# A change to a kernel

A Trainium2 kernel in raw Bass. Each change is traced through the code before it is run; then its result is given, and at the end why.

## The inputs

From the reference program:

~~~python
D_MODEL = 1024
BATCH = 1
SEQ = 256
DEPTH = 2
DEC_BATCH = 8
DEC_SEQ = 4
PAST_LEN = 2048
PAGE_SIZE = 128
N_A_LAYERS = (DEPTH + 1) // 2
N_B_LAYERS = DEPTH // 2
N_VRES = max(N_B_LAYERS - 1, 0)
CHUNK = 128
A_WIDTH = 2 * D_MODEL
A_GROUPS = 8
A_GROUP_DIM = A_WIDTH // A_GROUPS
HEAD_DIM = 64
N_HEADS = D_MODEL // HEAD_DIM
LORA_W = 64
LORA_A = 64
LORA_V = 32
LORA_G = 160
D_FF = 2816
N_EXPERTS = 8
TOP_K = 2
RMS_EPS = 1e-6
LN_EPS = 1e-5
GN_EPS = 64e-5
kernel_name = "gmlp_chunk_rwkv7_hybrid_step"
~~~

The reference program's inputs, by name, type and shape:

~~~text
x_prompt: float32 [1, 256, 1024]
x_sample: float32 [8, 4, 1024]
state_shift: float32 [1, 8, 1024]
state_wkv: float32 [1, 8, 16, 64, 64]
norm_mix_g: float32 [2, 1024]
norm_ffn_g: float32 [2, 1024]
norm_out_g: float32 [1024]
a_w_in: float32 [1, 1024, 4096]
a_b_in: float32 [1, 4096]
a_ln_g: float32 [1, 2048]
a_ln_b: float32 [1, 2048]
a_w_s: float32 [1, 8, 128, 128]
a_b_s: float32 [1, 8, 128]
a_w_out: float32 [1, 2048, 1024]
b_mu: float32 [1, 6, 1024]
b_w_rkv: float32 [1, 3, 1024, 1024]
b_w0: float32 [1, 1024]
b_w1: float32 [1, 1024, 64]
b_w2: float32 [1, 64, 1024]
b_a0: float32 [1, 1024]
b_a1: float32 [1, 1024, 64]
b_a2: float32 [1, 64, 1024]
b_v0: float32 [0, 1024]
b_v1: float32 [0, 1024, 32]
b_v2: float32 [0, 32, 1024]
b_g1: float32 [1, 1024, 160]
b_g2: float32 [1, 160, 1024]
b_k_k: float32 [1, 1024]
b_k_a: float32 [1, 1024]
b_r_k: float32 [1, 16, 64]
b_lnx_g: float32 [1, 1024]
b_lnx_b: float32 [1, 1024]
b_w_out: float32 [1, 1024, 1024]
f_w_gate: float32 [1, 1024, 2816]
f_w_up: float32 [1, 1024, 2816]
f_w_down: float32 [1, 2816, 1024]
m_router: float32 [1, 1024, 8]
m_w_gate: float32 [1, 8, 1024, 2816]
m_w_up: float32 [1, 8, 1024, 2816]
m_w_down: float32 [1, 8, 2816, 1024]
~~~

## The kernel

This version passes the check below. Parts that the changes do not touch are left out, as marked.

~~~python
from contextlib import ExitStack
import concourse.bass as bass
from concourse import mybir
ALU = mybir.AluOpType
ACT = mybir.ActivationFunctionType
AX_X = mybir.AxisListType.X
F32 = mybir.dt.float32
F32R = mybir.dt.float32r
I32 = mybir.dt.int32
U32 = mybir.dt.uint32
P = 128
D, DC = 1024, 8
NP_, NB, NS = 256, 8, 4
SMP = NB * NS
T = NP_ + SMP
TILES = ((0, 128), (128, 128), (256, 32))
AW, AC = 2048, 16
G = 8
FF, FC = 2816, 22
H, HD = 16, 64
LW, LG = 64, 160
E_, CAP = 8, 96
CH = 64
RMS_EPS, LN_EPS, GN_EPS = 1e-6, 1e-5, 64e-5
DECAY = 0.6065306597126334
LEVELS = (1, 2, 4, 8, 16, 32)
SLOT = 2048
RING = 4
MRING = 11
ARENA = 49328
HRING = 3
EPIECES = 33
def trunk_kernel(nc, a, out):
    with ExitStack() as ctx:
        def sb(name, shape, dt=F32):
            return ctx.enter_context(nc.sbuf_tensor(name, shape, dt))
        def sem(name):
            return ctx.enter_context(nc.semaphore(name))
        banks = [ctx.enter_context(nc.psum_tensor(f"bank{i}", [P, 512], F32)) for i in range(8)]
        xT = sb("xT", [P, DC, T])
        vec = sb("vec", [P, 256])
        vecrows = sb("vecrows", [P, 2, P])
        omka = sb("omka", [P, DC])
# ... lines 44 to 48 left out
        rinv = sb("rinv", [P, T])
        with nc.sbuf_tensor("arena", [P, ARENA], F32) as arena:
            pass
        ering = sb("ering", [P, MRING, SLOT])
        wH = sb("wH", [P, HRING, SLOT], F32R)
        wL = sb("wL", [P, HRING, SLOT], F32R)
        xgH, xgL = [sb(name, [P, DC, CAP], F32R) for name in ("xgH", "xgL")]
        hH, hL = [sb(name, [P, FC, CAP], F32R) for name in ("hH", "hL")]
        emem = sb("emem", [P, 8752])
        def view(off, n, pattern=None, parts=P, mem=None, **kw):
            v = (arena if mem is None else mem)[0:parts, off:off + n]
            return v.rearrange(pattern, **kw) if pattern else v
        def tokens(off, chunks=DC):
            return view(off, chunks * T, "p (c t) -> p c t", c=chunks)
        def slot(i, pattern, parts=P, n=SLOT, off=0, **kw):
            return view(i * SLOT + off, n, pattern, parts=parts, **kw)
        B = [RING * SLOT + DC * T * k for k in range(10)]
        TOK = B[9] + DC * T
        CHN = TOK + 9 * D
        VEC_ROWS = [("norm_mix_g", 16), ("norm_ffn_g", 16), ("norm_out_g", 8), ("a_b_in", 32),
                    ("b_mu", 48), ("b_w0", 8), ("b_a0", 8), ("b_k_k", 8), ("b_k_a", 8), ("b_r_k", 8),
                    ("b_lnx_g", 8), ("b_lnx_b", 8), ("state_shift", 64)]
        col, at = {}, 0
# ... lines 72 to 74 left out
        VEC_N = at
        def vcol(name, c):
            return vec[:, col[name] + c:col[name] + c + 1]
        hT = tokens(B[0])
# ... lines 79 to 89 left out
        lnst = view(CHN + 2 * G * P + G * SMP, 3 * 4 * 6, "p (i q s) -> p i q s", i=3, q=4)
        lnmv = view(CHN + 2 * G * P + G * SMP + 72, 6, "p (i s) -> p i s", i=3)
        lnrs = view(CHN + 2 * G * P + G * SMP + 78, 6, "p (i s) -> p i s", i=3)
        hF = tokens(B[3], FC)
        sgF = view(B[1], 4 * T, "p (b t) -> p b t", b=4)
        xxT, m0T, m1T = tokens(B[1]), tokens(B[2]), tokens(B[3])
        mixbuf = (m0T, m1T)
        QR = view(B[4], 2 * DC * T, "p (c r t) -> p c r t", c=DC, r=2)
        kT, vfT, aT, dT = tokens(B[6]), tokens(B[7]), tokens(B[8]), tokens(B[9])
        kkT = tokens(B[1])
        t1T = tokens(B[0])
# ... lines 101 to 106 left out
        MS = view(B[0], 8 * 512, "p (h m t) -> p h m t", h=8, m=4)
        XX = view(B[0] + 4096, 8 * 256, "p (h x t) -> p h x t", h=8, x=2)
        KL, KA, BL, BA = range(4)
# ... lines 110 to 140 left out
        def eview(off, n, pattern=None, parts=P, **kw):
            return view(off, n, pattern, parts=parts, mem=emem, **kw)
# ... lines 143 to 148 left out
        GT = eview(4672, T, parts=CAP)
# ... lines 150 to 152 left out
        rbase = 256
        def rt3(k, dt=F32):
            v_ = eview(rbase + 32 * k, 27, "p (i e) -> p i e", i=3)
            return v_ if dt is F32 else v_.bitcast(dt)
        logit, top, topi, topf = rt3(0), rt3(1), rt3(2, U32), rt3(3)
        oh1, gate, chosen, place, wts = rt3(4), rt3(5), rt3(6), rt3(7), rt3(8)
        most = eview(rbase + 300, 2)
        most_i = eview(rbase + 302, 1).bitcast(I32)
        S = {}
        for name in """const pool_order vec_in x_in ws_in wsS_in router_in vec_ready vec_tr tr_ready xt_ready sq_ready
            norm_sum rms_ready rinv_ready h_ready omka_ready ws_tr ws_copied ws_masked z_ready gelu_done
            v_tr v_evac v_aggr v_std v_rstd v_norm mix_ready mix_add mix_done ao_ready ffg_ready ffu_ready
            sg_ready hf_ready fd_ready masks memz last_cols last_tr last_rows shift_out xx_ready mx_ready
            lo1_ready lo1_done lo2_ready lo2_done kvr_ready kvr_done kk_raw kk_sq kn_ready kn_root kk_chain
            rk_ready rb_ready bon_ready scan_ready pc_ready tk_tr tk_act tk_dve sc_ready ms_ready xt0_ready
            xt_tr x0_ready t1_ready t1_done x_ready x_done w1_ready w1_done u_ready u_done s_ready s_scaled
            s_done y_ready y_done st_tr st_row st_out nat_in q_vx q_ux q_out gn_mean gn_yc gn_sq gn_var
            gn_root g_ready yg_ready wo_ready r_const r_logit r_chain r_exp r_e r_sel r_pos r_most r_gate
            h_tr h_act h_dve e_sx e_xg e_xga e_xgd e_piece e_hi e_lo e_sg e_he e_htr e_hh e_hl e_sgx e_gtr e_ya e_yd
            e_gt e_sc e_xt o_iota chunkv_out y_out q_pe q_act q_dve exp_ready scaled rows_in gn_chain""".split():
            S[name] = sem(name)
        landed = [sem(f"landed{i}") for i in range(RING)]
        eland = [sem(f"expert_landed{i}") for i in range(MRING)]
        pieces = []
        def piece(loads, sem_name, value):
            pieces.append((loads, sem_name, value))
        w_in = a["a_w_in"][0].rearrange("(k p) n -> p k n", p=P)
# ... lines 180 to 188 left out
        w_u = a["f_w_up"][0].rearrange("(k p) n -> p k n", p=P)
        for q in range(11):
            for w, name in ((w_g, "ffg_ready"), (w_u, "ffu_ready")):
                piece([(lambda s: slot(s, "p (k n) -> p k n", k=DC), w[:, :, 256 * q:256 * q + 256])],
                      name, 2 * q + 2)
        w_d = a["f_w_down"][0].rearrange("(k p) n -> p k n", p=P)
        for c in range(DC):
            for hf in range(2):
                piece([(lambda s: slot(s, "p (k n) -> p k n", k=11, n=11 * P),
                        w_d[:, 11 * hf:11 * hf + 11, P * c:P * c + P])], "fd_ready", 2 * c + hf + 1)
        piece([(lambda s: slot(s, "p (k n) -> p k n", n=512, k=DC), a["b_w1"][0].rearrange("(k p) n -> p k n", p=P)),
               (lambda s: slot(s, "p (k n) -> p k n", n=512, off=512, k=DC),
                a["b_a1"][0].rearrange("(k p) n -> p k n", p=P))], "lo1_ready", 2)
# ... lines 202 to 216 left out
        sums, arrival = [0] * RING, []
        for n, (loads, _, _) in enumerate(pieces):
            sums[n % RING] += 16 * len(loads)
            arrival.append(sums[n % RING])
        A_IN, A_OUT, F_GU, F_D = 0, 16, 24, 46
        def norm_pe(k, sq):
            for c in range(DC):
                nc.tensor.wait_ge(S["sq_ready"], DC * k + c + 1)
                mm = nc.tensor.matmul(banks[6][:, 0:T], ones[:, :], sq[:, c, :],
                                      start=(c == 0), stop=(c == DC - 1))
            mm.then_inc(S["norm_sum"], 1)
        def norm_act(k, sq):
            for c in range(DC):
                nc.scalar.wait_ge(S["xt_ready"], DC * k + c + 1)
                nc.scalar.activation(sq[:, c, :], xT[:, c, :], ACT.Square).then_inc(S["sq_ready"], 1)
            nc.scalar.wait_ge(S["norm_sum"], k + 1)
            nc.scalar.activation(rt[:, :], banks[6][:, 0:T], ACT.Sqrt, bias=eps[:, 0:1],
                                 scale=1.0 / D).then_inc(S["rms_ready"], 1)
        def norm_dve(k, gain, dst):
            nc.vector.wait_ge(S["rms_ready"], k + 1)
            nc.vector.reciprocal(rinv[:, :], rt[:, :]).then_inc(S["rinv_ready"], 1)
            nc.vector.wait_ge(S["rinv_ready"], k + 1)
            for c in range(DC):
                nc.vector.scalar_tensor_tensor(
                    out=dst[:, c, :], in0=xT[:, c, :], scalar=vec[:, gain + c:gain + c + 1],
                    in1=rinv[:, :], op0=ALU.mult, op1=ALU.mult).then_inc(S["h_ready"], 1)
# ... lines 243 to 246 left out
        def gap():
            if q_at[0] < len(q_steps):
                steps.append(q_steps[q_at[0]])
                q_at[0] += 1
# ... lines 251 to 273 left out
        def expert_load(sp, e, i, used=None):
            dst = ering[:, i % MRING, :].rearrange("p (k n) -> p k n", k=DC if i < 22 else 2)
            if i < 22:
                w = a["m_w_up" if i % 2 else "m_w_gate"][0, e].rearrange("(k p) n -> p k n", p=P)
                src = w[:, :, 256 * (i // 2):256 * (i // 2) + 256]
            else:
                src = a["m_w_down"][0].rearrange("e (r k p) n -> (e r) p k n", k=2, p=P)[e * 11 + (i - 22)]
            if used is not None:
                sp.wait_ge(S["e_lo"], used)
            sp.dma_start(dst, src).then_inc(eland[i % MRING], 16)
        Q_PE = ("q_score", "q_score", "q_s0t", "q_xtr", "q_qs", "q_t1", "q_xt2", "q_w1r", "q_u", "q_y", "q_st", "q_otr")
        Q_ACT = ("q_s0", "q_s0", "q_x", "q_w1t", "q_t1c", "q_w1", "q_uc", "q_yc", "q_oc", "q_oc")
        Q_DVE = ("q_ms", "q_ms", "q_xt0", "q_xt0", "q_xt2c", "q_stm", "q_stm", "q_send")
        def q_wait(eng, what, p, nth=0):
            for name, order in (("q_pe", Q_PE), ("q_act", Q_ACT), ("q_dve", Q_DVE)):
                if what in order:
                    eng.wait_ge(S[name], len(order) * p + order.index(what) + nth + 1)
        def hrows(h2):
            return slice(64 * h2, 64 * h2 + 64)
        def bc(ap, axis, shape):
            return ap.unsqueeze(axis).to_broadcast(shape)
# ... lines 295 to 300 left out
            def stream(lo, hi):
                for n in range(lo, hi):
                    if n >= RING:
                        _, name, value = pieces[n - RING]
                        sp.wait_ge(S[name], value)
                    for dst, src in pieces[n][0]:
                        sp.dma_start(dst(n % RING), src).then_inc(landed[n % RING], 16)
# ... lines 308 to 367 left out
            def step(ins):
                count[0] += 1
                ins.then_inc(S["pool_order"], 1)
                pool.wait_ge(S["pool_order"], count[0])
# ... lines 372 to 458 left out
        def _(act):
# ... lines 460 to 479 left out
            act.dma_start(router, a["m_router"][0].rearrange("(k p) e -> p k e", p=P)).then_inc(S["router_in"], 16)
            act.wait_ge(S["const"], 7)
            norm_act(0, tokens(B[2]))
            for g_ in range(32):
                act.wait_ge(S["z_ready"], g_ + 1)
                c = (g_ + 16) % 32
                dst = uT[:, c, :] if c < 16 else vT[:, c - 16, :]
                nc.scalar.activation(dst, banks[g_ % 4][:, 0:T], ACT.Gelu,
                                     bias=vcol("a_b_in", c)).then_inc(S["gelu_done"], 1)
                if g_ == 20:
                    act.wait_ge(S["v_aggr"], 3)
                    for i, (_, n) in enumerate(TILES):
                        nc.scalar.activation(lnrs[0:n, i, 0:1], lnmv[0:n, i, 1:2], ACT.Sqrt,
                                             bias=eps[0:n, 1:2]).then_inc(S["v_std"], 1)
            norm_act(1, tokens(B[2]))
            for q in range(11):
                for j in range(2):
                    n = 2 * q + j
                    act.wait_ge(S["ffg_ready"], n + 1)
                    if n >= 4:
                        act.wait_ge(S["hf_ready"], n - 3)
                    nc.scalar.activation(sgF[:, n % 4, :], banks[j][:, 0:T], ACT.Silu).then_inc(S["sg_ready"], 1)
            norm_act(2, tokens(B[2]))
            s_ = nc.scalar
            for hf in range(2):
                act.wait_ge(S["last_tr"], hf + 1)
                s_.activation(shrow[:, 512 * hf:512 * hf + 512], banks[4 + hf][0:1 + NB, :], ACT.Copy) \
                    .then_inc(S["last_rows"], 1)
            act.wait_ge(S["lo1_ready"], 1)
            s_.activation(lw1, banks[0][0:LW, 0:T], ACT.Tanh).then_inc(S["lo1_done"], 1)
            act.wait_ge(S["lo1_ready"], 2)
            s_.activation(la1, banks[1][0:LW, 0:T], ACT.Copy).then_inc(S["lo1_done"], 1)
            act.wait_ge(S["lo1_ready"], 3)
            s_.activation(lg1[:, 0, :], banks[2][:, 0:T], ACT.Sigmoid).then_inc(S["lo1_done"], 1)
# ... lines 514 to 635 left out
            def e_w_high(n, i):
                j = i % EPIECES
                act.wait_ge(eland[j % MRING], (n + i // EPIECES) * 48 + 16 * (j // MRING + 1))
                if not (isinstance(n, int) and EPIECES * n + i < HRING):
                    act.wait_ge(S["e_piece"], n * EPIECES + (i - HRING + 1))
                s_.activation(wH[:, j % HRING, :], ering[:, j % MRING, :], ACT.Copy).then_inc(S["e_hi"], 1)
            def e_x_high(n):
                for q in range(2):
                    act.wait_ge(S["e_xg"], 2 * n + (q + 1))
                    s_.activation(xgH[:, 4 * q:4 * q + 4, :], banks[6 + q][:, 0:4 * CAP].rearrange("p (c s) -> p c s", c=4),
                                  ACT.Copy).then_inc(S["e_xga"], 1)
            def e_prologue(n):
                e_w_high(n, 0)
                e_x_high(n)
                e_w_high(n, 1)
            def e_result(n):
                act.wait_ge(S["e_piece"], (n + 1) * EPIECES)
                s_.activation(yS[:, 0:512], banks[4][0:CAP, :], ACT.Copy).then_inc(S["e_ya"], 1)
            def e_gates(n):
                act.wait_ge(S["e_gtr"], n + 1)
                s_.activation(GT, banks[4][0:CAP, 0:T], ACT.Copy).then_inc(S["e_gt"], 1)
# ... lines 657 to 694 left out
            for c in range(DC):
                act.wait_ge(S["e_xt"], DC * (E_ - 1) + c + 1)
                s_.activation(sq[:, c, :], xT[:, c, :], ACT.Square).then_inc(S["sq_ready"], 1)
            act.wait_ge(S["norm_sum"], 5)
            s_.activation(rt[:, :], banks[0][:, 0:T], ACT.Sqrt, bias=eps[:, 0:1], scale=1.0 / D).then_inc(S["rms_ready"], 1)
            for n in range(0, 6, 2):
                act.wait_ge(S["h_tr"], 6 + n + 1)
# ... lines 702 to 705 left out
        @block.vector
        def _(dve):
            v = nc.vector
            v_tr = S["vec_tr"]
            dve.wait_ge(v_tr, 1)
            v.tensor_copy(vec[:, 0:VEC_N], banks[7][:, 0:VEC_N]).then_inc(S["vec_ready"], 1)
            for c in range(DC):
                dve.wait_ge(S["tr_ready"], c + 1)
                v.tensor_copy(xT[:, c, :], banks[c % 2][:, 0:T]).then_inc(S["xt_ready"], 1)
            for hf in range(2):
                dve.wait_ge(S["ws_tr"], hf + 1)
                v.tensor_copy(wsT[:, 4 * hf:4 * hf + 4, :], banks[4 + hf][:, :].rearrange("p (g t) -> p g t", g=4)) \
                    .then_inc(S["ws_copied"], 1)
            dve.wait_ge(S["vec_ready"], 1)
            v.tensor_scalar(omka[:, :], vec[:, col["b_k_a"]:col["b_k_a"] + DC], -1.0, 1.0, ALU.mult, ALU.add) \
                .then_inc(S["omka_ready"], 1)
            norm_dve(0, col["norm_mix_g"], hT)
            tb = (4, 5, 7)
            for q in range(4):
                dve.wait_ge(S["v_tr"], q + 1)
                for i, (_, n) in enumerate(TILES):
                    v.tensor_copy(vtok[0:n, i, 512 * q:512 * q + 512], banks[tb[i]][0:n, :])
# ... lines 728 to 732 left out
            for i, (_, n) in enumerate(TILES):
                v.reciprocal(lnrs[0:n, i, 1:2], lnrs[0:n, i, 0:1]).then_inc(S["v_rstd"], 1)
            dve.wait_ge(S["rows_in"], 16 * (4 + NB))
            for i, (_, n) in enumerate(TILES):
# ... lines 737 to 742 left out
            for c in range(AC):
# ... lines 744 to 746 left out
                if c:
                    dve.wait_ge(S["mix_add"], c)
                    v.tensor_tensor(vT[:, c - 1, :], mixT[:, (c - 1) % 8, :], uT[:, c - 1, :], ALU.mult) \
                        .then_inc(S["mix_done"], 1)
            dve.wait_ge(S["mix_add"], AC)
            v.tensor_tensor(vT[:, AC - 1, :], mixT[:, 7, :], uT[:, AC - 1, :], ALU.mult).then_inc(S["mix_done"], 1)
            for c in range(DC):
                dve.wait_ge(S["ao_ready"], c + 1)
                v.tensor_tensor(xT[:, c, :], banks[c % 4][:, 0:T], xT[:, c, :], ALU.add).then_inc(S["xt_ready"], 1)
            norm_dve(1, col["norm_ffn_g"], hT)
            for q in range(11):
                for j in range(2):
                    n = 2 * q + j
                    dve.wait_ge(S["ffu_ready"], n + 1)
                    dve.wait_ge(S["sg_ready"], n + 1)
                    v.tensor_tensor(hF[:, n, :], banks[2 + j][:, 0:T], sgF[:, n % 4, :], ALU.mult) \
                        .then_inc(S["hf_ready"], 1)
            for c in range(DC):
                dve.wait_ge(S["fd_ready"], 2 * c + 2)
                v.tensor_tensor(xT[:, c, :], banks[c % 4][:, 0:T], xT[:, c, :], ALU.add).then_inc(S["xt_ready"], 1)
            norm_dve(2, col["norm_mix_g"] + 8, hT)
            dve.wait_ge(S["h_ready"], 3 * DC)
            dve.wait_ge(S["mix_done"], AC)
            hs = hT[:, :, NP_:T].rearrange("p c (b s) -> p c b s", s=NS)
            xs = xxT[:, :, NP_:T].rearrange("p c (b s) -> p c b s", s=NS)
            v.tensor_copy(lastc[:, :, 0:1], hT[:, :, NP_ - 1:NP_]).then_inc(S["last_cols"], 1)
            v.tensor_copy(lastc[:, :, 1:1 + NB], hs[:, :, :, NS - 1]).then_inc(S["last_cols"], 1)
            v.tensor_tensor(xxT[:, :, 1:NP_], hT[:, :, 0:NP_ - 1], hT[:, :, 1:NP_], ALU.subtract).then_inc(S["xx_ready"], 1)
            v.tensor_scalar(xxT[:, :, 0:1], hT[:, :, 0:1], -1.0, None, ALU.mult).then_inc(S["xx_ready"], 1)
            v.tensor_tensor(xs[:, :, :, 1:NS], hs[:, :, :, 0:NS - 1], hs[:, :, :, 1:NS], ALU.subtract) \
                .then_inc(S["xx_ready"], 1)
            shift = vec[:, col["state_shift"]:col["state_shift"] + 64].rearrange("p (b c) -> p c b", c=DC)
            v.tensor_tensor(xs[:, :, :, 0], shift, hs[:, :, :, 0], ALU.subtract).then_inc(S["xx_ready"], 1)
            dve.wait_ge(S["xx_ready"], 4)
            free_after = (None, None, ("lo1_ready", 1), ("lo1_ready", 2), ("lo1_ready", 3), ("kvr_ready", 8))
# ... lines 782 to 793 left out
                v.tensor_scalar(t1T[:, c, :], aT[:, c, :], vcol("b_k_a", c), omka[:, c:c + 1], ALU.mult, ALU.add) \
# ... lines 795 to 822 left out
            v.tensor_tensor(QR[:, :, 1, :], QR[:, :, 1, :], rkT, ALU.mult).then_inc(S["scaled"], 1)
# ... lines 824 to 826 left out
            v.tensor_tensor(QR[:, :, 0, :], QR[:, :, 0, :], dT, ALU.mult).then_inc(S["scaled"], 1)
            dve.wait_ge(S["exp_ready"], 3)
            v.tensor_tensor(kT, kT, t1T, ALU.mult).then_inc(S["scaled"], 1)
            v.tensor_tensor(aT, aT, t1T, ALU.mult).then_inc(S["scaled"], 1)
# ... lines 831 to 842 left out
            for st in steps:
# ... lines 844 to 892 left out
                    v.tensor_copy(XXq[:, :, 1, :], bc(ident[0:SMP, 0:SMP], 1, [SMP, 2, SMP])).then_inc(S["q_dve"], 1)
# ... lines 894 to 902 left out
                elif k == "q_st":
# ... lines 904 to 907 left out
                    for h2 in range(2):
                        hr, hc = hrows(h2), slice(64 * h2, 64 * h2 + 64)
                        v.tensor_tensor(Send[hr], S0bd[hr, :, hc], bc(pc[hr, p, 4:12], 2, [64, NB, 64]), ALU.mult) \
                            .then_inc(S["q_dve"], 1)
                    q_wait(dve, "q_st", p)
                    q_wait(dve, "q_stm", p, 1)
                    v.tensor_tensor(Send, banks[7][:, :].rearrange("p (b i) -> p b i", b=NB), Send, ALU.add) \
                        .then_inc(S["q_dve"], 1)
            for c in range(DC):
                dve.wait_ge(S["gn_mean"], c + 1)
                v.scalar_tensor_tensor(out=yT[:, c, :], in0=banks[2 + c % 2][:, 0:T], scalar=-1.0 / HD, in1=yT[:, c, :],
                                       op0=ALU.mult, op1=ALU.add).then_inc(S["gn_yc"], 1)
            for c in range(DC):
                dve.wait_ge(S["gn_root"], c + 1)
                v.reciprocal(t1T[:, c, :], t1T[:, c, :]).then_inc(S["gn_chain"], 1)
                dve.wait_ge(S["gn_chain"], 3 * c + 1)
                v.scalar_tensor_tensor(out=yT[:, c, :], in0=yT[:, c, :], scalar=vcol("b_lnx_g", c), in1=t1T[:, c, :],
                                       op0=ALU.mult, op1=ALU.mult).then_inc(S["gn_chain"], 1)
                dve.wait_ge(S["gn_chain"], 3 * c + 2)
                v.scalar_tensor_tensor(out=yT[:, c, :], in0=yT[:, c, :], scalar=vcol("b_lnx_b", c), in1=bonT[:, c, :],
                                       op0=ALU.add, op1=ALU.add).then_inc(S["gn_chain"], 1)
                dve.wait_ge(S["gn_chain"], 3 * c + 3)
                dve.wait_ge(S["g_ready"], c + 1)
                v.tensor_tensor(yT[:, c, :], banks[6 + c % 2][:, 0:T], yT[:, c, :], ALU.mult).then_inc(S["yg_ready"], 1)
            for c in range(DC):
                dve.wait_ge(S["wo_ready"], c + 1)
                v.tensor_tensor(xT[:, c, :], banks[c % 4][:, 0:T], xT[:, c, :], ALU.add).then_inc(S["xt_ready"], 1)
            norm_dve(3, col["norm_ffn_g"] + 8, tokens(B[8]))
            chain = [0]
            def link(ins):
                chain[0] += 1
                ins.then_inc(S["r_chain"], 1)
                dve.wait_ge(S["r_chain"], chain[0])
            dve.wait_ge(S["r_const"], 4)
            for i, (_, n) in enumerate(TILES):
                dve.wait_ge(S["r_logit"], 3)
                link(v.tensor_copy(logit[0:n, i, 0:8], banks[i // 2][0:n, 8 * i:8 * i + 8]))
                link(v.max(out=top[0:n, i, 0:8], in_=logit[0:n, i, 0:8]))
                v.tensor_tensor(wts[0:n, i, 0:1], top[0:n, i, 1:2], top[0:n, i, 0:1], ALU.subtract).then_inc(S["r_e"], 1)
                link(v.max_index(out=topi[0:n, i, 0:8], in_max=top[0:n, i, 0:8], in_values=logit[0:n, i, 0:8]))
                link(v.tensor_copy(topf[0:n, i, 0:2], topi[0:n, i, 0:2]))
# ... lines 949 to 962 left out
            def e_slots(e):
                for i, (_, n) in enumerate(TILES):
                    v.tensor_scalar(Sx[0:n, i, :], slots_i[0:n, :], place[0:n, i, bass.ds(e, 1)],
                                    chosen[0:n, i, bass.ds(e, 1)], ALU.is_equal, ALU.mult).then_inc(S["e_sx"], 1)
            def e_gates(e):
                for i, (_, n) in enumerate(TILES):
                    v.tensor_scalar(Sg[0:n, i, :], slots_i[0:n, :], place[0:n, i, bass.ds(e, 1)],
                                    gate[0:n, i, bass.ds(e, 1)], ALU.is_equal, ALU.mult).then_inc(S["e_sgx"], 1)
            def e_w_low(n, i):
                dve.wait_ge(S["e_hi"], n * EPIECES + (i + 1))
                j = i % EPIECES
                v.tensor_tensor(wL[:, j % HRING, :], ering[:, j % MRING, :], wH[:, j % HRING, :].bitcast(F32),
                                ALU.subtract).then_inc(S["e_lo"], 1)
            def e_x_low(n):
                for q in range(2):
                    dve.wait_ge(S["e_xga"], 2 * n + (q + 1))
                    v.tensor_tensor(xgL[:, 4 * q:4 * q + 4, :],
                                    banks[6 + q][:, 0:4 * CAP].rearrange("p (c s) -> p c s", c=4),
                                    xgH[:, 4 * q:4 * q + 4, :].bitcast(F32), ALU.subtract).then_inc(S["e_xgd"], 1)
            def e_prologue(n, e):
                e_slots(e)
                e_w_low(n, 0)
                e_x_low(n)
                e_w_low(n, 1)
            def e_result(n):
                dve.wait_ge(S["e_piece"], (n + 1) * EPIECES)
                v.tensor_copy(yS[:, 512:1024], banks[5][0:CAP, :]).then_inc(S["e_yd"], 1)
            def e_add(n, c):
                dve.wait_ge(S["e_sc"], n * DC + (c + 1))
                v.tensor_tensor(xT[:, c, :], banks[6 + c % 2][:, 0:T], xT[:, c, :], ALU.add).then_inc(S["e_xt"], 1)
# ... lines 993 to 1030 left out
            def e_tail(n, e):
                e_result(n)
                e_gates(e)
                for c in range(DC):
                    e_add(n, c)
# ... lines 1036 to 1044 left out
                    v.tensor_scalar(slots_i, slots_i, float(CAP), None, ALU.add).then_inc(S["o_iota"], 1)
# ... lines 1046 to 1063 left out
        def _(pe):
            t = nc.tensor
            pe.wait_ge(S["const"], 7)
            pe.wait_ge(S["vec_in"], 16 * len(VEC_ROWS))
            t.transpose(banks[7][:, 0:P], vecrows[:, 0, :], ident[:, :])
            t.transpose(banks[7][:, P:VEC_N], vecrows[0:VEC_N - P, 1, :], ident[0:VEC_N - P, 0:VEC_N - P]) \
                .then_inc(S["vec_tr"], 1)
            pe.wait_ge(S["x_in"], 48)
            for c in range(DC):
                if c >= 2:
                    pe.wait_ge(S["xt_ready"], c - 1)
                for i, (t0, n) in enumerate(TILES):
                    mm = t.transpose(banks[c % 2][:, t0:t0 + n], xtok[0:n, i, P * c:P * c + P], ident[0:n, 0:n])
                mm.then_inc(S["tr_ready"], 1)
            pe.wait_ge(S["ws_in"], 16)
            for g_ in range(G):
                mm = t.transpose(banks[4 + g_ // 4][:, P * (g_ % 4):P * (g_ % 4) + P], wsraw[:, g_, :], ident[:, :])
                if g_ % 4 == 3:
                    mm.then_inc(S["ws_tr"], 1)
            norm_pe(0, tokens(B[2]))
            pe.wait_ge(S["ws_copied"], 2)
            n_piece = [0]
            def arrived():
                n = n_piece[0]
                n_piece[0] += 1
                pe.wait_ge(landed[n % RING], arrival[n])
                return n % RING
            def v_transposes(q):
                pe.wait_ge(S["gelu_done"], 4 * q + 4)
                if q:
                    pe.wait_ge(S["v_evac"], 3 * q)
                for i, (t0, n) in enumerate(TILES):
                    for j in range(4):
                        mm = t.transpose(banks[(4, 5, 7)[i]][0:n, P * j:P * j + P], vT[:, 4 * q + j, t0:t0 + n],
                                         ident[:, :])
                mm.then_inc(S["v_tr"], 1)
# ... lines 1100 to 1115 left out
            for c in range(AC):
# ... lines 1117 to 1124 left out
                mm.then_inc(S["mix_ready"], 1)
            pe.wait_ge(S["mix_done"], AC)
            for c in range(DC):
                w = slot(arrived(), "p (k n) -> p k n", k=AC)
                if c >= 4:
                    pe.wait_ge(S["xt_ready"], DC + c - 3)
                for k in range(AC):
                    mm = t.matmul(banks[c % 4][:, 0:T], w[:, k, :], vT[:, k, :], start=(k == 0), stop=(k == AC - 1))
                mm.then_inc(S["ao_ready"], 1)
            norm_pe(1, tokens(B[2]))
            pe.wait_ge(S["h_ready"], 2 * DC)
            for q in range(11):
                for up in range(2):
                    w = slot(arrived(), "p (k n) -> p k n", k=DC)
                    for j in range(2):
                        if q:
                            pe.wait_ge(S["hf_ready" if up else "sg_ready"], 2 * q + j - 1)
                        for k in range(DC):
                            mm = t.matmul(banks[2 * up + j][:, 0:T], w[:, k, P * j:P * j + P], hT[:, k, :],
                                          start=(k == 0), stop=(k == DC - 1))
                        mm.then_inc(S["ffu_ready" if up else "ffg_ready"], 1)
            pe.wait_ge(S["hf_ready"], FC)
            for c in range(DC):
                if c >= 4:
                    pe.wait_ge(S["xt_ready"], 2 * DC + c - 3)
                for hf in range(2):
                    w = slot(arrived(), "p (k n) -> p k n", k=11, n=11 * P)
                    for k in range(11):
                        mm = t.matmul(banks[c % 4][:, 0:T], w[:, k, :], hF[:, 11 * hf + k, :],
                                      start=(hf == 0 and k == 0), stop=(hf == 1 and k == 10))
                    mm.then_inc(S["fd_ready"], 1)
            norm_pe(2, tokens(B[2]))
            pe.wait_ge(S["last_cols"], 2)
            for hf in range(2):
                for j in range(4):
                    mm = t.transpose(banks[4 + hf][0:1 + NB, P * j:P * j + P], lastc[:, 4 * hf + j, :], ident[:, :])
                mm.then_inc(S["last_tr"], 1)
            def project(bank, w, x, ks, inc, first_wait=None):
                for k in range(ks):
                    if first_wait is not None:
                        pe.wait_ge(S["mx_ready"], first_wait + k + 1)
                    mm = t.matmul(bank, w(k), x[:, k, :], start=(k == 0), stop=(k == ks - 1))
                if inc:
                    mm.then_inc(S[inc], 1)
# ... lines 1169 to 1503 left out
            def e_gather(n):
                pe.wait_ge(S["e_sx"], 3 * n + 3)
                for q in range(2):
                    for j in range(4):
                        c = 4 * q + j
                        for i, (_, rows) in enumerate(TILES):
                            mm = t.matmul(banks[6 + q][:, CAP * j:CAP * j + CAP], htok[0:rows, i, P * c:P * c + P],
                                          Sx[0:rows, i, :], start=(i == 0), stop=(i == 2), skip_group_check=True)
                    mm.then_inc(S["e_xg"], 1)
            def product(dst, lhs, rhs, k, start, stop):
                for m, (l, r) in enumerate(((0, 0), (0, 1), (1, 0))):
                    mm = t.matmul(dst, lhs[l][:, k, :], rhs[r], start=(start and m == 0), stop=(stop and m == 2),
                                  skip_group_check=True)
                return mm
            def e_gates(n):
                pe.wait_ge(S["e_ya"], n + 1)
                pe.wait_ge(S["e_sgx"], 3 * n + 3)
                for i, (t0, rows) in enumerate(TILES):
                    mm = t.transpose(banks[4][0:CAP, t0:t0 + rows], Sg[0:rows, i, :], ident[0:rows, 0:rows])
                mm.then_inc(S["e_gtr"], 1)
            def e_scatter(n, c):
                if c == 0:
                    pe.wait_ge(S["e_yd"], n + 1)
                    pe.wait_ge(S["e_gt"], n + 1)
                if c >= 2:
                    pe.wait_ge(S["e_xt"], n * DC + (c - 1))
                t.matmul(banks[6 + c % 2][:, 0:T], yS[:, P * c:P * c + P], GT, start=True, stop=True) \
                    .then_inc(S["e_sc"], 1)
# ... lines 1532 to 1571 left out
            def e_tail(n):
                e_gates(n)
                for c in range(DC):
                    e_scatter(n, c)
# ... lines 1576 to 1604 left out
OUTS = {"y_prompt": (1, NP_, D), "y_sample": (NB, NS, D), "chunk_v": (1, NB, NS, AW), "shift_prompt": (1, 1, D),
        "wkv_prompt": (1, 1, H, HD, HD), "shift_sample": (1, NB, D), "wkv_sample": (1, NB, H, HD, HD)}
def kernel(**inputs):
# ... lines 1608 to 1612 left out
    for name, value in inputs.items():
# ... lines 1614 to 1617 left out
        a[name] = nc.dram_tensor(name, value.shape, mybir.dt.from_np(value.dtype), kind="ExternalInput").ap()
    out = {name: nc.dram_tensor("out_" + name, shape, F32, kind="ExternalOutput").ap() for name, shape in OUTS.items()}
# ... lines 1620 to 1623 left out
~~~

## The check

Each version is built for the chip and then run in the instruction-level simulator with its race detector on. The run must end, and the outputs must be finite and agree with the reference within bounds. A version can fail by a data race, a semaphore race, a deadlock, NaN or inf, wrong values, a read of memory that it has not written, or a refusal by the build. The simulator fills memory that was never written with NaN and refuses most reads of bytes that still belong to an earlier tile.

## Change 1, to the kernel above

~~~diff
--- before.py
+++ after.py
@@ -28,6 +28,7 @@
 RING = 4
 MRING = 11
 ARENA = 49328
+FRING = 3
 HRING = 3
 EPIECES = 33
 def trunk_kernel(nc, a, out):
@@ -49,6 +50,15 @@
         rinv = sb("rinv", [P, T])
         with nc.sbuf_tensor("arena", [P, ARENA], F32) as arena:
             pass
+        with ExitStack() as ff:
+            def sbf(name, shape, dt=F32R):
+                return ff.enter_context(nc.sbuf_tensor(name, shape, dt))
+            fring = sbf("fring", [P, RING, SLOT], F32)
+            fxH, fxL = sbf("fxH", [P, DC, T]), sbf("fxL", [P, DC, T])
+            fhH, fhL = sbf("fhH", [P, FC, T]), sbf("fhL", [P, FC, T])
+            fwH, fwL = sbf("fwH", [P, FRING, SLOT]), sbf("fwL", [P, FRING, SLOT])
+            sgF = sbf("sgF", [P, 4, T], F32)
+            hfF = sbf("hfF", [P, 4, T], F32)
         ering = sb("ering", [P, MRING, SLOT])
         wH = sb("wH", [P, HRING, SLOT], F32R)
         wL = sb("wL", [P, HRING, SLOT], F32R)
@@ -90,8 +100,7 @@
         lnst = view(CHN + 2 * G * P + G * SMP, 3 * 4 * 6, "p (i q s) -> p i q s", i=3, q=4)
         lnmv = view(CHN + 2 * G * P + G * SMP + 72, 6, "p (i s) -> p i s", i=3)
         lnrs = view(CHN + 2 * G * P + G * SMP + 78, 6, "p (i s) -> p i s", i=3)
-        hF = tokens(B[3], FC)
-        sgF = view(B[1], 4 * T, "p (b t) -> p b t", b=4)
+        hF = tokens(B[3])
         xxT, m0T, m1T = tokens(B[1]), tokens(B[2]), tokens(B[3])
         mixbuf = (m0T, m1T)
         QR = view(B[4], 2 * DC * T, "p (c r t) -> p c r t", c=DC, r=2)
@@ -159,8 +168,8 @@
         most = eview(rbase + 300, 2)
         most_i = eview(rbase + 302, 1).bitcast(I32)
         S = {}
-        for name in """const pool_order vec_in x_in ws_in wsS_in router_in vec_ready vec_tr tr_ready xt_ready sq_ready
-            norm_sum rms_ready rinv_ready h_ready omka_ready ws_tr ws_copied ws_masked z_ready gelu_done
+        for name in """const pool_order vec_in x_in ws_in wsS_in router_in vec_ready tr_ready xt_ready sq_ready
+            norm_sum rms_ready rinv_ready h_ready f_hi f_lo f_xh f_xl ws_tr ws_copied ws_masked z_ready gelu_done
             v_tr v_evac v_aggr v_std v_rstd v_norm mix_ready mix_add mix_done ao_ready ffg_ready ffu_ready
             sg_ready hf_ready fd_ready masks memz last_cols last_tr last_rows shift_out xx_ready mx_ready
             lo1_ready lo1_done lo2_ready lo2_done kvr_ready kvr_done kk_raw kk_sq kn_ready kn_root kk_chain
@@ -169,7 +178,7 @@
             s_done y_ready y_done st_tr st_row st_out nat_in q_vx q_ux q_out gn_mean gn_yc gn_sq gn_var
             gn_root g_ready yg_ready wo_ready r_const r_logit r_chain r_exp r_e r_sel r_pos r_most r_gate
             h_tr h_act h_dve e_sx e_xg e_xga e_xgd e_piece e_hi e_lo e_sg e_he e_htr e_hh e_hl e_sgx e_gtr e_ya e_yd
-            e_gt e_sc e_xt o_iota chunkv_out y_out q_pe q_act q_dve exp_ready scaled rows_in gn_chain""".split():
+            e_gt e_sc e_xt o_iota chunkv_out y_out q_pe q_act q_dve exp_ready scaled rows_in""".split():
             S[name] = sem(name)
         landed = [sem(f"landed{i}") for i in range(RING)]
         eland = [sem(f"expert_landed{i}") for i in range(MRING)]
@@ -190,12 +199,12 @@
         for q in range(11):
             for w, name in ((w_g, "ffg_ready"), (w_u, "ffu_ready")):
                 piece([(lambda s: slot(s, "p (k n) -> p k n", k=DC), w[:, :, 256 * q:256 * q + 256])],
-                      name, 2 * q + 2)
+                      "f_lo", 2 * q + (name == "ffu_ready") + 1)
         w_d = a["f_w_down"][0].rearrange("(k p) n -> p k n", p=P)
         for c in range(DC):
             for hf in range(2):
                 piece([(lambda s: slot(s, "p (k n) -> p k n", k=11, n=11 * P),
-                        w_d[:, 11 * hf:11 * hf + 11, P * c:P * c + P])], "fd_ready", 2 * c + hf + 1)
+                        w_d[:, 11 * hf:11 * hf + 11, P * c:P * c + P])], "f_lo", 22 + 2 * c + hf + 1)
         piece([(lambda s: slot(s, "p (k n) -> p k n", n=512, k=DC), a["b_w1"][0].rearrange("(k p) n -> p k n", p=P)),
                (lambda s: slot(s, "p (k n) -> p k n", n=512, off=512, k=DC),
                 a["b_a1"][0].rearrange("(k p) n -> p k n", p=P))], "lo1_ready", 2)
@@ -218,7 +227,11 @@
         for n, (loads, _, _) in enumerate(pieces):
             sums[n % RING] += 16 * len(loads)
             arrival.append(sums[n % RING])
-        A_IN, A_OUT, F_GU, F_D = 0, 16, 24, 46
+        F_GU, FPIECES = 24, 38
+        def f_words(n):
+            return SLOT if n < 22 else 11 * P
+        def f_used(n):
+            return ("ffu_ready" if n % 2 else "ffg_ready", n - n % 2 + 2) if n < 22 else ("fd_ready", n - 21)
         def norm_pe(k, sq):
             for c in range(DC):
                 nc.tensor.wait_ge(S["sq_ready"], DC * k + c + 1)
@@ -491,15 +504,37 @@
                     for i, (_, n) in enumerate(TILES):
                         nc.scalar.activation(lnrs[0:n, i, 0:1], lnmv[0:n, i, 1:2], ACT.Sqrt,
                                              bias=eps[0:n, 1:2]).then_inc(S["v_std"], 1)
+            def f_w_high(n):
+                act.wait_ge(landed[(F_GU + n) % RING], arrival[F_GU + n])
+                if n >= FRING:
+                    act.wait_ge(S[f_used(n - FRING)[0]], f_used(n - FRING)[1])
+                w = f_words(n)
+                nc.scalar.activation(fwH[:, n % FRING, 0:w], fring[:, (F_GU + n) % RING, 0:w], ACT.Copy) \
+                    .then_inc(S["f_hi"], 1)
+            act.wait_ge(S["mix_done"], AC)
+            act.wait_ge(S["chunkv_out"], 16)
+            f_w_high(0)
+            f_w_high(1)
             norm_act(1, tokens(B[2]))
-            for q in range(11):
-                for j in range(2):
-                    n = 2 * q + j
-                    act.wait_ge(S["ffg_ready"], n + 1)
-                    if n >= 4:
-                        act.wait_ge(S["hf_ready"], n - 3)
-                    nc.scalar.activation(sgF[:, n % 4, :], banks[j][:, 0:T], ACT.Silu).then_inc(S["sg_ready"], 1)
-            norm_act(2, tokens(B[2]))
+            for c in range(DC):
+                act.wait_ge(S["h_ready"], DC + c + 1)
+                nc.scalar.activation(fxH[:, c, :], hF[:, c, :], ACT.Copy).then_inc(S["f_xh"], 1)
+            for n in range(FPIECES):
+                if n and n % 2 == 0 and n <= 22:
+                    for j in range(2):
+                        m = n - 2 + j
+                        act.wait_ge(S["hf_ready"], m + 1)
+                        nc.scalar.activation(fhH[:, m, :], hfF[:, m % 4, :], ACT.Copy).then_inc(S["f_xh"], 1)
+                if n % 2 == 1 and n < 22:
+                    for j in range(2):
+                        m = n - 1 + j
+                        act.wait_ge(S["ffg_ready"], m + 1)
+                        if m >= 4:
+                            act.wait_ge(S["hf_ready"], m - 3)
+                        nc.scalar.activation(sgF[:, m % 4, :], banks[j][:, 0:T], ACT.Silu).then_inc(S["sg_ready"], 1)
+                if n + 2 < FPIECES:
+                    f_w_high(n + 2)
+            norm_act(2, tokens(B[1]))
             s_ = nc.scalar
             for hf in range(2):
                 act.wait_ge(S["last_tr"], hf + 1)
@@ -706,19 +741,17 @@
         @block.vector
         def _(dve):
             v = nc.vector
-            v_tr = S["vec_tr"]
-            dve.wait_ge(v_tr, 1)
+            dve.wait_ge(S["tr_ready"], 1)
             v.tensor_copy(vec[:, 0:VEC_N], banks[7][:, 0:VEC_N]).then_inc(S["vec_ready"], 1)
             for c in range(DC):
-                dve.wait_ge(S["tr_ready"], c + 1)
+                dve.wait_ge(S["tr_ready"], c + 2)
                 v.tensor_copy(xT[:, c, :], banks[c % 2][:, 0:T]).then_inc(S["xt_ready"], 1)
             for hf in range(2):
                 dve.wait_ge(S["ws_tr"], hf + 1)
                 v.tensor_copy(wsT[:, 4 * hf:4 * hf + 4, :], banks[4 + hf][:, :].rearrange("p (g t) -> p g t", g=4)) \
                     .then_inc(S["ws_copied"], 1)
             dve.wait_ge(S["vec_ready"], 1)
-            v.tensor_scalar(omka[:, :], vec[:, col["b_k_a"]:col["b_k_a"] + DC], -1.0, 1.0, ALU.mult, ALU.add) \
-                .then_inc(S["omka_ready"], 1)
+            v.tensor_scalar(omka[:, :], vec[:, col["b_k_a"]:col["b_k_a"] + DC], -1.0, 1.0, ALU.mult, ALU.add)
             norm_dve(0, col["norm_mix_g"], hT)
             tb = (4, 5, 7)
             for q in range(4):
@@ -753,17 +786,40 @@
             for c in range(DC):
                 dve.wait_ge(S["ao_ready"], c + 1)
                 v.tensor_tensor(xT[:, c, :], banks[c % 4][:, 0:T], xT[:, c, :], ALU.add).then_inc(S["xt_ready"], 1)
-            norm_dve(1, col["norm_ffn_g"], hT)
-            for q in range(11):
-                for j in range(2):
-                    n = 2 * q + j
-                    dve.wait_ge(S["ffu_ready"], n + 1)
-                    dve.wait_ge(S["sg_ready"], n + 1)
-                    v.tensor_tensor(hF[:, n, :], banks[2 + j][:, 0:T], sgF[:, n % 4, :], ALU.mult) \
-                        .then_inc(S["hf_ready"], 1)
-            for c in range(DC):
-                dve.wait_ge(S["fd_ready"], 2 * c + 2)
-                v.tensor_tensor(xT[:, c, :], banks[c % 4][:, 0:T], xT[:, c, :], ALU.add).then_inc(S["xt_ready"], 1)
+            def f_w_low(n):
+                dve.wait_ge(S["f_hi"], n + 1)
+                w = f_words(n)
+                v.tensor_tensor(fwL[:, n % FRING, 0:w], fring[:, (F_GU + n) % RING, 0:w],
+                                fwH[:, n % FRING, 0:w].bitcast(F32), ALU.subtract).then_inc(S["f_lo"], 1)
+            f_w_low(0)
+            f_w_low(1)
+            norm_dve(1, col["norm_ffn_g"], hF)
+            for c in range(DC):
+                dve.wait_ge(S["f_xh"], c + 1)
+                v.tensor_tensor(fxL[:, c, :], hF[:, c, :], fxH[:, c, :].bitcast(F32), ALU.subtract).then_inc(S["f_xl"], 1)
+            for n in range(FPIECES):
+                if n and n % 2 == 0 and n <= 22:
+                    for j in range(2):
+                        m = n - 2 + j
+                        dve.wait_ge(S["ffu_ready"], m + 1)
+                        dve.wait_ge(S["sg_ready"], m + 1)
+                        if m >= 4:
+                            dve.wait_ge(S["f_xl"], DC + m - 3)
+                        v.tensor_tensor(hfF[:, m % 4, :], banks[2 + j][:, 0:T], sgF[:, m % 4, :], ALU.mult) \
+                            .then_inc(S["hf_ready"], 1)
+                    for j in range(2):
+                        m = n - 2 + j
+                        dve.wait_ge(S["f_xh"], DC + m + 1)
+                        v.tensor_tensor(fhL[:, m, :], hfF[:, m % 4, :], fhH[:, m, :].bitcast(F32), ALU.subtract) \
+                            .then_inc(S["f_xl"], 1)
+                if n >= 24 and n % 2 == 0:
+                    c = (n - 24) // 2
+                    dve.wait_ge(S["fd_ready"], 2 * c + 2)
+                    v.tensor_tensor(xT[:, c, :], banks[c % 4][:, 0:T], xT[:, c, :], ALU.add).then_inc(S["xt_ready"], 1)
+                if n + 2 < FPIECES:
+                    f_w_low(n + 2)
+            dve.wait_ge(S["fd_ready"], 2 * DC)
+            v.tensor_tensor(xT[:, DC - 1, :], banks[(DC - 1) % 4][:, 0:T], xT[:, DC - 1, :], ALU.add).then_inc(S["xt_ready"], 1)
             norm_dve(2, col["norm_mix_g"] + 8, hT)
             dve.wait_ge(S["h_ready"], 3 * DC)
             dve.wait_ge(S["mix_done"], AC)
@@ -919,21 +975,21 @@
                                        op0=ALU.mult, op1=ALU.add).then_inc(S["gn_yc"], 1)
             for c in range(DC):
                 dve.wait_ge(S["gn_root"], c + 1)
-                v.reciprocal(t1T[:, c, :], t1T[:, c, :]).then_inc(S["gn_chain"], 1)
-                dve.wait_ge(S["gn_chain"], 3 * c + 1)
+                v.reciprocal(t1T[:, c, :], t1T[:, c, :]).then_inc(S["r_chain"], 1)
+                dve.wait_ge(S["r_chain"], 3 * c + 1)
                 v.scalar_tensor_tensor(out=yT[:, c, :], in0=yT[:, c, :], scalar=vcol("b_lnx_g", c), in1=t1T[:, c, :],
-                                       op0=ALU.mult, op1=ALU.mult).then_inc(S["gn_chain"], 1)
-                dve.wait_ge(S["gn_chain"], 3 * c + 2)
+                                       op0=ALU.mult, op1=ALU.mult).then_inc(S["r_chain"], 1)
+                dve.wait_ge(S["r_chain"], 3 * c + 2)
                 v.scalar_tensor_tensor(out=yT[:, c, :], in0=yT[:, c, :], scalar=vcol("b_lnx_b", c), in1=bonT[:, c, :],
-                                       op0=ALU.add, op1=ALU.add).then_inc(S["gn_chain"], 1)
-                dve.wait_ge(S["gn_chain"], 3 * c + 3)
+                                       op0=ALU.add, op1=ALU.add).then_inc(S["r_chain"], 1)
+                dve.wait_ge(S["r_chain"], 3 * c + 3)
                 dve.wait_ge(S["g_ready"], c + 1)
                 v.tensor_tensor(yT[:, c, :], banks[6 + c % 2][:, 0:T], yT[:, c, :], ALU.mult).then_inc(S["yg_ready"], 1)
             for c in range(DC):
                 dve.wait_ge(S["wo_ready"], c + 1)
                 v.tensor_tensor(xT[:, c, :], banks[c % 4][:, 0:T], xT[:, c, :], ALU.add).then_inc(S["xt_ready"], 1)
             norm_dve(3, col["norm_ffn_g"] + 8, tokens(B[8]))
-            chain = [0]
+            chain = [3 * DC]
             def link(ins):
                 chain[0] += 1
                 ins.then_inc(S["r_chain"], 1)
@@ -1067,7 +1123,7 @@
             pe.wait_ge(S["vec_in"], 16 * len(VEC_ROWS))
             t.transpose(banks[7][:, 0:P], vecrows[:, 0, :], ident[:, :])
             t.transpose(banks[7][:, P:VEC_N], vecrows[0:VEC_N - P, 1, :], ident[0:VEC_N - P, 0:VEC_N - P]) \
-                .then_inc(S["vec_tr"], 1)
+                .then_inc(S["tr_ready"], 1)
             pe.wait_ge(S["x_in"], 48)
             for c in range(DC):
                 if c >= 2:
@@ -1132,28 +1188,42 @@
                     mm = t.matmul(banks[c % 4][:, 0:T], w[:, k, :], vT[:, k, :], start=(k == 0), stop=(k == AC - 1))
                 mm.then_inc(S["ao_ready"], 1)
             norm_pe(1, tokens(B[2]))
-            pe.wait_ge(S["h_ready"], 2 * DC)
-            for q in range(11):
-                for up in range(2):
-                    w = slot(arrived(), "p (k n) -> p k n", k=DC)
-                    for j in range(2):
-                        if q:
-                            pe.wait_ge(S["hf_ready" if up else "sg_ready"], 2 * q + j - 1)
-                        for k in range(DC):
-                            mm = t.matmul(banks[2 * up + j][:, 0:T], w[:, k, P * j:P * j + P], hT[:, k, :],
-                                          start=(k == 0), stop=(k == DC - 1))
-                        mm.then_inc(S["ffu_ready" if up else "ffg_ready"], 1)
-            pe.wait_ge(S["hf_ready"], FC)
-            for c in range(DC):
+            def f_product(bank, w2, x2, k, start, stop):
+                for m, (l, r) in enumerate(((0, 0), (1, 0), (0, 1))):
+                    mm = t.matmul(bank[:, 0:T], w2[l], x2[r][:, k, :], start=(start and m == 0), stop=(stop and m == 2))
+                return mm
+            for n in range(22):
+                q, up = n // 2, n % 2
+                n_piece[0] += 1
+                pe.wait_ge(S["f_lo"], n + 1)
+                w2 = [x[:, n % FRING, :].rearrange("p (k n) -> p k n", k=DC) for x in (fwH, fwL)]
+                for j in range(2):
+                    if q:
+                        pe.wait_ge(S["hf_ready" if up else "sg_ready"], 2 * q + j - 1)
+                    for k in range(DC):
+                        if n == 0 and j == 0:
+                            pe.wait_ge(S["f_xl"], k + 1)
+                        mm = f_product(banks[2 * up + j], [x[:, k, P * j:P * j + P] for x in w2], (fxH, fxL), k,
+                                       k == 0, k == DC - 1)
+                    mm.then_inc(S["ffu_ready" if up else "ffg_ready"], 1)
+            for n in range(22, FPIECES):
+                c, hf = (n - 22) // 2, n % 2
+                n_piece[0] += 1
                 if c >= 4:
                     pe.wait_ge(S["xt_ready"], 2 * DC + c - 3)
-                for hf in range(2):
-                    w = slot(arrived(), "p (k n) -> p k n", k=11, n=11 * P)
-                    for k in range(11):
-                        mm = t.matmul(banks[c % 4][:, 0:T], w[:, k, :], hF[:, 11 * hf + k, :],
-                                      start=(hf == 0 and k == 0), stop=(hf == 1 and k == 10))
-                    mm.then_inc(S["fd_ready"], 1)
-            norm_pe(2, tokens(B[2]))
+                elif c == 0 and hf == 0:
+                    pe.wait_ge(S["sg_ready"], FC)
+                elif c >= 2 and hf == 0:
+                    pe.wait_ge(S["hf_ready"], FC)
+                pe.wait_ge(S["f_lo"], n + 1)
+                w2 = [x[:, n % FRING, 0:11 * P].rearrange("p (k n) -> p k n", k=11) for x in (fwH, fwL)]
+                for k in range(11):
+                    if c == 0:
+                        pe.wait_ge(S["f_xl"], DC + 11 * hf + k + 1)
+                    mm = f_product(banks[c % 4], [x[:, k, :] for x in w2], (fhH, fhL), 11 * hf + k,
+                                   hf == 0 and k == 0, hf == 1 and k == 10)
+                mm.then_inc(S["fd_ready"], 1)
+            norm_pe(2, tokens(B[1]))
             pe.wait_ge(S["last_cols"], 2)
             for hf in range(2):
                 for j in range(4):
~~~

### Trace

1. Hunks in order.
 - `FRING = 3`.
 - Stack `ff` opens and closes where `arena` was freed: `fring`, `fxH/fxL`, `fhH/fhL`, `fwH/fwL`, `sgF`, `hfF`.
 - `hF` becomes `tokens(B[3])`; the arena `sgF` goes.
 - `vec_tr`, `omka_ready`, `gn_chain` go; `f_hi f_lo f_xh f_xl` come.
 - FFN pieces are released by `f_lo`; `A_IN, A_OUT, F_D` go; `f_words` and `f_used` are added.
 - ACT: weight and activation high parts, reordered Silu, `norm_act(2)` on B[1].
 - DVE: `tr_ready` shifted by one, low parts, products through `hfF`.
 - Group norm counts on `r_chain`, and `chain = [3 * DC]`.
 - PE: three float32r products per step, new waits, `norm_pe(2)` on B[1].

2. Addresses. Do the new buffers coincide with the arena as the code expects? The arena is freed before `ff` allocates, so `fring` starts at arena word 0 and covers 4*2048 = 8192 words, exactly the four slots. With T = 288: `fxH` 8192..10496 (B[0]), `fxL` ..12800 (B[1]), `fhH` (22*288 = 6336) ..19136, `fhL` ..25472, `fwH` ..31616, `fwL` ..37760, `sgF` ..38912, `hfF` ..40064. CHN is 31232 + 9216 = 40448, and the arena ends at 49328, so the peak does not grow. `ff` is closed before `ering`, whose base is unchanged.

3. Ring and landing. FFN pieces start at 24 and there are 22 + 16 = 38. `f_w_high(n)` waits `landed[(24+n) % 4]` at `arrival[24+n]`, then reads the `fring` slot of the same index, filled by `slot(n % RING)` in the same words; a down piece is 11*128 = 1408, as in `f_words`. Release: gate q gives `f_lo` 2q+1, up gives 2q+2, down gives 22+2c+hf+1, all n+1. Could a refill beat ACT's read? `f_w_low(n)` waits `f_hi` n+1, so `f_lo` n+1 implies that both reads are finished. PE bumps `n_piece` 38 times, so later `arrived()` calls stay aligned.

4. Split weight ring. `f_w_high(3)` overwrites slot 0 after `f_used(0)` = `ffg_ready` 2, both matmul groups of piece 0. `f_used(1)` = `ffu_ready` 2; `f_used(21)` = `ffu_ready` 22; `f_used(22)` = `fd_ready` 1; `f_w_high(37)` waits `f_used(34)` = `fd_ready` 13. Is `fwL` guarded too? DVE writes it only after `f_hi` n+1, which followed the same wait. That holds.

5. Inputs. ACT copies `hF[c]` after `h_ready` DC+c+1; DVE subtracts after `f_xh` c+1; PE starts after `f_xl` k+1. `hF` (15104..17408) lies inside `fhH`; can an early `fhH` write destroy it? The first `fhH` write waits `hf_ready` 1, which needs `ffu_ready` 1, which comes after PE saw `f_xl` 8, so every read of `hF` is complete. Square buffer B[2] was drained before `norm_sum`.

6. First trips for deadlock. Pieces 0, 1 and 2 are converted without needing FFN matmuls. PE n=0 gives `ffg` 2; ACT n=1 does Silu 0,1, then piece 3. PE n=1 gives `ffu` 2; DVE n=2 multiplies, ACT n=2 copies to `fhH` on `hf_ready` 1,2, and DVE subtracts on `f_xh` 9,10. PE n=2 needs `sg_ready` 1,2 and `f_lo` 3; PE n=3 needs `hf_ready` 1,2 and `f_lo` 4, issued by DVE at n=1. No cycle appears.

7. Middle trip. At m=4, Silu waits `hf_ready` 1 before reusing `sgF` slot 0. `hfF` slot 0 waits `f_xl` 9, after both DVE's and ACT's uses of m=0, since DVE's subtraction itself waited for ACT. PE n=10 waits `sg_ready` 9,10, given by ACT at n=9.

8. Hand-over and last trips. DVE n=22 finishes m=20,21, `f_xl` 30. PE n=22 waits `sg_ready` 22 for banks 0 and 1, and `f_xl` 9..19; n=23 waits 20..30. Piece 24 (c=1) uses bank 1, already read by Silu; c=2 and c=3 wait `hf_ready` 22 for banks 2 and 3. At c=4 the wait is `xt_ready` 17, met by DVE n=24. DVE n=24 waits `fd_ready` 2; PE n=23 needs `f_lo` 24, issued at DVE n=21. DVE n=25 waits `f_hi` 28, which needs `fd_ready` 3, available from piece 24 with `f_lo` 25. DVE n=36 adds c=6; the added pair after the loop does c=7. Progress is complete.

9. Is every float32r operand legal? ACT or DVE writes each as F32R, PE reads both sides as F32R, and the DVE subtraction reads a 4-byte F32 bitcast. Output is 288 columns in one bank, within the limit in the Trainium skill's PSUM page, and each bank has one open group: start only at first k and m=0. The terms hi·hi, lo·hi and hi·lo keep more precision than one rounded product.

10. Norm 2. Why B[1]? c=0 squares start while later c still read `fhH`, which covers B[2]; B[1] is `fxL`, last read at n=21. `hT` overwrites `fxH` after `rms_ready`; `xxT` overwrites the squares after PE has read them. B[2] and B[3] mixes follow `fd_ready` 16.

11. Semaphore merges. `tr_ready` 1 is the vector transpose; x chunk c is c+2, all increments from PE in order. `r_chain` gains 24 in group norm, and `link` starts at 24, DVE alone in the printed lines. The omka write lost its increment: its reader follows DVE waits such as `rinv_ready` and `h_ready`, raised by later instructions on the same engine, which the Trainium skill's PSUM page calls strict FIFO. Printed lines hold no wait on a deleted name. Semaphores go from 153 to 154.

12. Early `fwH/fwL` writes. They begin during the output projection. What else is in 25472..37760? ACT first waits `mix_done` AC, which closes reads of `uT` and `mixT` and the mixing matmuls, and `chunkv_out` 16, which covers the token store. PE still reads `vT`. `vT`'s offset is left out, as are Pool's and sync's early fills, so its disjointness is not established here; it cannot lie on B[2], where earlier norm squares were written under the same reads. Where `chunkv_out` is issued is also unseen; if behind an FFN stream, a cycle would be possible, but no printed line says so.

13. Weighing: no fault in the printed lines. The riskiest new access is the early write of `fwH`, closed for `uT`, `mixT` and `vtok` by `act.wait_ge(S["mix_done"], AC)` and `act.wait_ge(S["chunkv_out"], 16)`; the remainder rests on unseen offsets, so a race there ranks as the leading alternative. The forecast is a pass.

Verdict before the run: it passes the check (chance of passing: 77 in 100).

### Result

The version read memory that it had not written, or went out of bounds.

~~~text
RuntimeError: Attempt to read data for sbuf tensor fring (id: 17) accessed memory that's potentially conflicting with
  - arena (line 51, 
~~~

## Trying a fix

The message, cut after `line 51,`, says that a read through `fring` (id 17) met bytes recorded for `arena`, allocated at line 51. The change lets `f_w_high` and `f_w_low` read the FFN weights through `fring`, but every FFN load still takes `slot(s, ...)`, a view of `arena`. `act.wait_ge(landed[...], arrival[...])` orders the load before the read and the two addresses agree, yet the last writer of the bytes is `arena`, so the read is refused. Pointing the readers at `fring` without redirecting the loads set this off. A repair has to write and read these pieces through one tensor. Redirecting the gate/up loads and the down loads does so and keeps both readers; the pieces outside the FFN have `arena` on both sides already.

~~~diff
--- before.py
+++ after.py
@@ -199,10 +199,10 @@
         for q in range(11):
             for w, name in ((w_g, "ffg_ready"), (w_u, "ffu_ready")):
-                piece([(lambda s: slot(s, "p (k n) -> p k n", k=DC), w[:, :, 256 * q:256 * q + 256])],
+                piece([(lambda s: fring[:, s, :].rearrange("p (k n) -> p k n", k=DC), w[:, :, 256 * q:256 * q + 256])],
                       "f_lo", 2 * q + (name == "ffu_ready") + 1)
         w_d = a["f_w_down"][0].rearrange("(k p) n -> p k n", p=P)
         for c in range(DC):
             for hf in range(2):
-                piece([(lambda s: slot(s, "p (k n) -> p k n", k=11, n=11 * P),
+                piece([(lambda s: fring[:, s, 0:11 * P].rearrange("p (k n) -> p k n", k=11),
                         w_d[:, 11 * hf:11 * hf + 11, P * c:P * c + P])], "f_lo", 22 + 2 * c + hf + 1)
         piece([(lambda s: slot(s, "p (k n) -> p k n", n=512, k=DC), a["b_w1"][0].rearrange("(k p) n -> p k n", p=P)),
~~~

Each FFN piece is now written and read through `fring`, at the same slot and width: 2048 words, or 1408 for a down piece. No count, wait or space total changes, and later pieces write their slots through `arena` again before PE reads them. The risk is what the early stop hid: the `fwH` and `fwL` writes during the output projection may touch `vT`, whose offset is left out, and `chunkv_out` may come late. A pass is more likely. Chance of passing: 76 in 100.

The patched version passed the check.

The run confirms that loading through `fring` clears the refusal; it was not run on a chip. By the printed allocation order the same words are loaded and read as before, behind the same waits, so the patch only quiets the check and gives up no overlap. The passing run also met no fault in the early `fwH` and `fwL` writes. That the later pieces are read through `arena` rests partly on left-out lines.

## Why change 1 failed

The deciding rule comes from the stated check and the message: most reads, those of `f_w_high` and `f_w_low` among them, must go through the tensor that owns the bytes, whatever the addresses. Before the change the FFN loads and PE's reads both went through `slot`, so one tensor owned the bytes. By the printed allocation order both names cover the same words, so the DMA already put the right data where the copy reads, behind the `landed` wait. Only the checker objects.

The trace in hindsight. Step 3 went wrong, and with it step 13's "no fault in the printed lines". Step 2 found, correctly, that `fring` covers "exactly the four slots", and step 3 closed the landing because `f_w_high` reads the slot "filled by `slot(n % RING)` in the same words". Equal addresses were taken as enough, and the writer's tensor name was not compared with the reader's. The printed `view` takes `arena` when `mem is None`, and `slot` passes no `mem`. With the stated refusal of bytes belonging to an earlier tile, that settles the failure before the run.

Step 11's reason for the omka write holds. The Trainium skill's VectorE page says that program order and the DRAIN alone do not make a same-engine read-after-write safe, but the step rests on waits for increments that later instructions on the same in-order queue raise, such as `dve.wait_ge(S["h_ready"], 3 * DC)`. The patched version keeps that edit. The leading alternative in step 13, a race on `fwH`, did not show; the patched version keeps those writes.

To carry over. When a change re-allocates released memory under new names, check for each read through a new name, and for each later read through the old one, that the write feeding it, a DMA destination included, goes through that same name, since this simulator tracks which tensor owns the bytes and not only their addresses.
